# A change to a kernel

A Trainium2 kernel in raw Bass. Each change is traced through the code before it is run; then its result is given, and at the end why.

## The inputs

From the reference program:

~~~python
D_MODEL = 1024
BATCH = 1
SEQ = 256
DEPTH = 2
GRID_W = 64
CTX_LEN = 256
HEAD_DIM = 64
ROPE_THETA = 10000.0
NORM_EPS = 1e-6
NEG_INF = -1e30
SWA_HEADS = 8
SWA_KV_HEADS = 2
WINDOW = 128
BLOCK = 128
RWKV_HEADS = 8
RWKV_WIDTH = RWKV_HEADS * HEAD_DIM
DECAY_LORA = 64
AAA_LORA = 64
GATE_LORA = 128
RWKV_GN_EPS = 64e-5
DIFF_HEADS = 4
DIFF_V_DIM = 2 * HEAD_DIM
DIFF_SUBLN_EPS = 1e-5
N_BRANCHES = 3
D_FF = 2816
N_EXPERTS = 8
TOP_K = 2
D_FF_EXPERT = 3584
MOE_BLOCK = 128
N_DENSE = (DEPTH + 1) // 2
N_MOE = DEPTH // 2
SWA_Q = SWA_HEADS * HEAD_DIM
SWA_KV = SWA_KV_HEADS * HEAD_DIM
RWKV_SPLITS = (RWKV_WIDTH, RWKV_WIDTH, RWKV_WIDTH, DECAY_LORA, DECAY_LORA, AAA_LORA, AAA_LORA, GATE_LORA)
RWKV_COLS = 3 * RWKV_WIDTH + 2 * DECAY_LORA + 2 * AAA_LORA + GATE_LORA
DIFF_QK = DIFF_HEADS * 2 * HEAD_DIM
DIFF_V = DIFF_HEADS * DIFF_V_DIM
IN_SPLITS = (SWA_Q, SWA_KV, SWA_KV, RWKV_COLS, DIFF_QK, DIFF_QK, DIFF_V, N_BRANCHES * D_MODEL)
~~~

The reference program's inputs, by name, type and shape:

~~~text
x: float32 [1, 256, 1024]
c: float32 [1, 1024]
ctx: float32 [1, 256, 1024]
c_ctx: float32 [1024]
ada_w: float32 [2, 1024, 6144]
ada_b: float32 [2, 6144]
pre_mix_g: float32 [2, 1024]
post_mix_g: float32 [2, 1024]
pre_ffn_g: float32 [2, 1024]
post_ffn_g: float32 [2, 1024]
w_in: float32 [2, 1024, 7296]
swa_sink: float32 [2, 8]
rwkv_mu_prev: float32 [2, 1920]
rwkv_mu_next: float32 [2, 1920]
rwkv_w0: float32 [2, 2, 512]
rwkv_w_up: float32 [2, 2, 64, 512]
rwkv_a0: float32 [2, 2, 512]
rwkv_a_up: float32 [2, 2, 64, 512]
rwkv_g_up: float32 [2, 128, 512]
rwkv_k_k: float32 [2, 512]
rwkv_k_a: float32 [2, 512]
rwkv_r_k: float32 [2, 8, 64]
rwkv_lnx_g: float32 [2, 512]
rwkv_lnx_b: float32 [2, 512]
diff_lambda: float32 [2, 4, 64]
diff_subln_g: float32 [2, 128]
proj_swa: float32 [2, 512, 1024]
proj_rwkv: float32 [2, 512, 1024]
proj_diff: float32 [2, 512, 1024]
w_out: float32 [2, 1024, 1024]
ffn_w_gate: float32 [1, 1024, 2816]
ffn_w_up: float32 [1, 1024, 2816]
ffn_w_down: float32 [1, 2816, 1024]
router_w: float32 [1, 1024, 8]
moe_w_gate: float32 [1, 8, 1024, 3584]
moe_w_up: float32 [1, 8, 1024, 3584]
moe_w_down: float32 [1, 8, 3584, 1024]
~~~

## The kernel

This version passes the check below. Parts that the changes do not touch are left out, as marked.

~~~python
import math
from contextlib import ExitStack
import numpy as np
import concourse.bass as bass
from concourse import mybir
D = 1024
T = 512
SEQ = 256
KT = D // 128
HD = 64
CH = 64
NCH = T // CH
# ... lines 13 to 22 left out
KAPPA = math.exp(-0.5)
BWD = [3, 2, 1, 0, 7, 6, 5, 4]
# ... lines 25 to 33 left out
def tables():
# ... lines 35 to 40 left out
    for p in range(128):
        q = p % 64
        axis, half, i = q // 32, (q % 32) // 16, q % 16
# ... lines 44 to 50 left out
    eye = np.eye(128, dtype=f)
# ... lines 52 to 57 left out
    masks = [two(lambda d: later[d](c, r)), two(lambda d: later[d](c, r) | (c == r))]
# ... lines 59 to 62 left out
    masks = np.stack(masks, 1).reshape(128, -1)
# ... lines 64 to 68 left out
for _n, _w in [("eye", 128), ("perm", 128), ("swap", 128), ("blk", 128), ("ones", 128), ("cos", 256), ("sin", 256),
               ("band", 256), ("masks", 10 * 128), ("iota", 128),
# ... lines 71 to 74 left out
M_STRICT_T, M_INCL_T, M_LEVEL, M_PAIR_T, M_EYE = 0, 1, 2, 8, 9
class Ring:
    def __init__(self, banks, full, free):
# ... lines 78 to 83 stand in the diff
    def done(self, name=None):
        self.made += 1
        self.jobs[name] = self.made
    def take(self):
        self.taken += 1
        return self.banks[(self.taken - 1) % len(self.banks)]
# ... lines 90 to 109 left out
    def __call__(self, sem, k=1):
        self.n[sem.name] = self.n.get(sem.name, 0) + k
        return self.n[sem.name]
def trunk(nc, io, out, dbg=None, stop=None):
# ... lines 114 to 119 left out
    with ctx:
        def sb(name, shape, dt=f32):
            return ctx.enter_context(nc.sbuf_tensor(name, shape, dt))
        def sem(name):
            return ctx.enter_context(nc.semaphore(name))
        HT = sb("HT", [128, KT, T])
        AT = sb("AT", [128, KT, T])
        SLOTS, SLOT = 3, 4096
        WR = sb("WR", [128, SLOTS, SLOT])
        YA = sb("YA", [128, 4, T])
        YB = sb("YB", [128, 4, T])
        YC = sb("YC", [128, 4, T])
        tab = sb("tab", [128, TAB_W])
        vec = sb("vec", [128, 2 * VEC_L + 16])
        rep = sb("rep", [128, 2, 8 + 256])
        mods = sb("mods", [128, 48, 2])
        coef = sb("coef", [128, 4, KT, 2])
        silc = sb("silc", [128, KT, 2])
        muc = sb("muc", [128, RT_TILES])
        cvec = sb("cvec", [128, 32])
# ... lines 140 to 146 stand in the diff
        AR_W = 21100
        ar = sb("ar", [128, AR_W])
        def V(l, name, i=None):
            a, w = VEC[name]
            a += l * VEC_L
            return vec[:, a:a + w] if i is None else vec[:, a + i:a + i + 1]
# ... lines 153 to 155 left out
        eye, perm, swap, blk, ones = tb("eye"), tb("perm"), tb("swap"), tb("blk"), tb("ones")
        masks = tb("masks").rearrange("p (m d c) -> p m d c", m=10, d=2)
        def area(at, n, w=T):
            return ar[:, at:at + n * w].rearrange("p (n w) -> p n w", n=n)
        Rr, Rk, Rv, Rkk = area(0, 4), area(2048, 4), area(4096, 4), area(6144, 4)
        Ra = ar[:, 8192:12288].rearrange("p (d j t) -> p d j t", d=2, j=4)
        CW = CH + 1
# ... lines 163 to 181 stand in the diff
        Kd = area(5120, 4)
        Vt = area(7168, 4, 640)
        Pb = ar[:, 9728:9728 + 2048].rearrange("p (i c t) -> p i c t", i=2, c=2)
# ... lines 185 to 206 left out
        banks = [ctx.enter_context(nc.psum_tensor(f"bank{i}", [128, 512], f32))[:, :] for i in range(8)]
        A = Ring(banks[0:3], sem("a_full"), sem("a_free"))
        V_ = Ring(banks[3:6], sem("v_full"), sem("v_free"))
        S = Ring(banks[6:8], sem("s_full"), sem("s_free"))
        A2 = Ring(banks[0:3], sem("a2_full"), sem("a2_free"))
        V2 = Ring(banks[3:6], sem("v2_full"), sem("v2_free"))
        S2 = Ring(banks[6:8], sem("s2_full"), sem("s2_free"))
        flag_ready = sem("flag_ready")
        dve_step2 = sem("dve_step2")
        down_step = [sem("down_step_0"), sem("down_step_1")]
        w_in = [sem(f"weights_in_{i}") for i in range(SLOTS)]
        consts_in = sem("consts_in")
# ... lines 219 to 224 stand in the diff
        h_ready = sem("h_ready")
        sq_ready = sem("sq_ready")
        at_scaled = sem("at_scaled")
        at_ready = sem("at_ready")
        dve_step = sem("dve_step")
        act_step = sem("act_step")
        to_pe_a = sem("act_to_pe")
        to_pe_v = sem("vector_to_pe")
        to_act = sem("vector_to_act")
        to_dve = sem("act_to_vector")
        lam_in, lam_out = sem("exponent_ready"), sem("exponential_ready")
        to_pool = sem("vector_to_pool")
        p_ready = sem("p_ready")
        m_ready = sem("m_ready")
        es_ready = sem("es_ready")
# ... lines 240 to 242 left out
        def chunk(*parts):
            at, res = 0, []
# ... lines 245 to 250 left out
        for l in range(2):
# ... lines 252 to 275 left out
            else:
                chunk(kxn(io["router_w"][0], slice(0, NE)))
                first_moe = len(chunks)
                for e in range(NE):
# ... lines 280 to 282 left out
                    for j in range(ET // 4):
                        rows = slice(512 * j, 512 * j + 512)
                        chunk(kxn(io["moe_w_down"][0, e, rows, :], slice(0, D)))
        W = Stream(chunks, w_in, WR)
        W2 = Stream(chunks[first_moe:], [sem(f"overflow_weights_in_{i}") for i in range(SLOTS)], WR)
# ... lines 288 to 290 left out
        hq = [(q, h) for q in range(8) for h in range(2)]
        def pair(x, q, h):
            return x[64 * h:64 * h + 64, 64 * q:64 * q + 64]
# ... lines 294 to 299 stand in the diff
            if stop is not None and name == stop:
                done[0] = True
# ... lines 302 to 307 stand in the diff
        def _(pe):
            seen = Seen()
            pe.wait_ge(consts_in, 64)
            def mm(o, lhsT, rhs, first, last):
                return pe.matmul(o, lhsT, rhs, start=first, stop=last)
            def ada(l):
                if l == 0:
                    pe.wait_ge(silc_ready, seen(silc_ready))
                jobs = []
                def turn(j):
                    pe.wait_ge(A.free, jobs[j])
                    bank = V_.claim()
                    pe.wait_ge(V_.free, V_.due)
# ... lines 321 to 356 left out
            def recurrence_inputs(l):
# ... lines 358 to 385 left out
                for j in range(4):
                    bank = A.claim()
                    pe.wait_ge(A.free, A.due)
# ... lines 389 to 392 left out
                for j in range(4):
                    pe.wait_ge(to_pe_v, seen(to_pe_v))
                    bank = A.claim()
                    pe.wait_ge(A.free, A.due)
                    last = mm(bank, blk, tmpT[j % 2], True, True)
                    last.then_inc(A.full, 1)
                    A.done(("kknorm", l, j))
                for j in range(4):
                    pe.wait_ge(to_pe_v, seen(to_pe_v))
                    bank = V_.claim()
                    pe.wait_ge(V_.free, V_.due)
# ... lines 404 to 478 stand in the diff
                    for j in range(4):
                        pe.wait_ge(to_pe_v, seen(to_pe_v))
                        ring = V_ if what == "mean" else A
                        bank = ring.claim()
                        pe.wait_ge(ring.free, ring.due)
                        src = YA[:, j, c0:T] if what == "mean" else tmpO[j % 2][:, c0:T]
                        last = mm(bank[:, c0:T], blk, src, True, True)
                        last.then_inc(ring.full, 1)
                        ring.done(("gn" + what, l, j))
            def rope(l, tiles):
                for n, x in enumerate(tiles):
                    bank = V_.claim()
                    pe.wait_ge(V_.free, V_.due)
                    last = mm(bank[:, 0:SEQ], perm, x[:, SEQ:T], True, True)
                    last.then_inc(V_.full, 1)
                    V_.done(("rope", l, n))
# ... lines 495 to 500 stand in the diff
                pe.wait_ge(*landed())
                w = w8(arrive(), 256)
                feature_major(w, 1, 0, A, ("ks", l))
                bank = V_.claim()
                pe.wait_ge(V_.free, V_.due)
                for b in range(4):
                    for k in range(KT):
                        last = mm(bank[:, 128 * b:128 * b + 128], AT[:, k, 128 * b:128 * b + 128], w[:, k, 128:256],
# ... lines 509 to 538 left out
            def attention(l):
                its = items(l)
                def scores(n):
                    kind, u, qb = its[n]
# ... lines 543 to 553 left out
                def turn(n):
                    kind, u, qb = its[n]
# ... lines 556 to 562 left out
                def values(n):
                    kind, u, qb = its[n]
# ... lines 565 to 706 left out
            def experts(p, A, V_, S, W):
# ... lines 708 to 738 left out
                for e in range(NE):
# ... lines 740 to 761 left out
                    for h in range(2):
                        ys.append(S.banks[(S.made + h) % 2])
                        pe.wait_ge(S.free, max(0, S.made + h - 1))
                    for j in range(ET // 4):
                        pe.wait_ge(*W.landed())
                        w = W.arrive().rearrange("p (k n) -> p k n", k=4)
                        for k in range(4):
                            f_ = 4 * j + k
                            for h in range(2):
                                last = mm(ys[h], hidm[:, f_, :], w[:, k, 512 * h:512 * h + 512], f_ == 0, f_ == ET - 1)
                                if f_ == ET - 1:
                                    last.then_inc(S.full, 1)
# ... lines 774 to 777 left out
                        else:
                            W.release(S)
                combine(NE - 1)
            for l in range(2):
                if stage(f"ada{l}"):
                    ada(l)
                    norm(0)
# ... lines 785 to 795 stand in the diff
                if stage(f"ffn{l}"):
                    norm(C0s[l])
                    (ffn if l == 0 else moe)(l)
        done[0] = False
        marks.clear()
        @block.scalar
        def _(act):
# ... lines 803 to 806 left out
            def a(ins, s, wait=False):
                own[s.name] = own.get(s.name, 0) + 1
                ins.then_inc(s, 1)
                if wait:
                    act.wait_ge(s, own[s.name])
            def f(out, in_, func, **k):
                return act.activation(out, in_, func, **k)
            def free(ins, name=None):
                ins.then_inc(A.free, 1)
                if name is not None:
                    marks[name] = A.taken
# ... lines 818 to 829 left out
            def norm(l, c0, which):
# ... lines 831 to 837 left out
                for k in range(KT):
                    for s in range(c0 // SEQ, 2):
                        act.wait_ge(at_scaled, seen(at_scaled))
                        ins = f(AT[:, k, SEQ * s:SEQ * s + SEQ], AT[:, k, SEQ * s:SEQ * s + SEQ], ACT.Identity,
                                bias=mods[:, (0 if which == "mix" else 24) + k, s:s + 1])
                    a(ins, at_ready)
            def recurrence_inputs(l):
# ... lines 845 to 848 left out
                for d in range(2):
                    for j in range(4):
# ... lines 851 to 853 left out
                        if n >= 2:
                            act.wait_ge(to_act, seen(to_act))
# ... lines 856 to 862 left out
                act.wait_ge(V_.free, V_.jobs[(("rw", l, 3), 2)])
                a(f(sgd, gdin, ACT.Sigmoid), to_pe_a)
                for j in range(4):
                    bank = A.take()
                    act.wait_ge(A.full, A.taken)
                    free(f(YB[:, j, :], bank[:, :], ACT.Copy), ("g", l, j))
                act.wait_ge(to_act, seen(to_act, 2))
                for j in range(4):
                    bank = A.take()
                    act.wait_ge(A.full, A.taken)
                    if j:
# ... lines 874 to 909 stand in the diff
                    bank = A.take()
                    act.wait_ge(A.full, A.taken)
                    if j:
                        act.wait_ge(to_act, seen(to_act))
                    free(f(RS[:, 0, c0:T], bank[:, c0:T], ACT.Sqrt, bias=cvec[:, 1:2]), ("gnroot", l, j))
                act.wait_ge(to_act, seen(to_act))
# ... lines 916 to 927 left out
            def attention(l):
                its = items(l)
                for n in range(len(its) + 1):
                    if n < len(its):
                        kind, u, qb = its[n]
# ... lines 933 to 945 left out
                    if n >= 1:
                        kind, u, qb = its[n - 1]
# ... lines 948 to 1006 left out
            def experts(p, A, V_, S):
                for e in range(NE):
                    for j in range(ET // 2):
# ... lines 1010 to 1012 left out
                        if m >= 0:
                            act.wait_ge(V_.free, V_.jobs[("hid", p, m // (ET // 2), m % (ET // 2))])
                        f(htm[:, j % 2, :], bank[:, 0:2 * CAP], ACT.Silu).then_inc(A.free, 1)
                        marks[("silu", p, e, j)] = A.taken
                    if e:
                        act.wait_ge(V_.full, V_.jobs[("combine", p, e - 1)])
                    for h in range(2):
                        bank = S.take()
                        act.wait_ge(S.full, S.taken)
                        f(Ysb[:, 512 * h:512 * h + 512], bank[:, :], ACT.Copy).then_inc(S.free, 1)
            for l in range(2):
# ... lines 1024 to 1028 left out
                if stage(f"rwstep{l}"):
                    for i in range(NCH):
                        recurrence_step(l, i)
# ... lines 1032 to 1037 stand in the diff
                if stage(f"ffn{l}"):
                    norm(l, C0s[l], "ffn")
                    (ffn if l == 0 else moe)(l)
            if done[0]:
                f(cvec[:, 30:31], cvec[:, 0:1], ACT.Copy).then_inc(act_step, 1)
        done[0] = False
        @block.vector
        def _(dve):
# ... lines 1046 to 1048 left out
            def v(ins, s=None, wait=True):
                s = s or chain[0]
                own[s.name] = own.get(s.name, 0) + 1
                ins.then_inc(s, 1)
                if wait:
                    dve.wait_ge(s, own[s.name])
            def vf(ins, wait=True):
                ins.then_inc(V_.free, 1)
                if wait:
                    dve.wait_ge(V_.free, V_.taken)
            TT, TS, STT = dve.tensor_tensor, dve.tensor_scalar, dve.scalar_tensor_tensor
# ... lines 1060 to 1077 left out
            def norm(l, c0, which):
# ... lines 1079 to 1081 left out
                for k in range(KT):
                    for s in range(c0 // SEQ, 2):
                        c = slice(SEQ * s, SEQ * s + SEQ)
                        v(STT(AT[:, k, c], HT[:, k, c], coef[:, ci, k, s:s + 1], RS[:, 1, c], ALU.mult, ALU.mult),
                          at_scaled, wait=False)
            def recurrence_inputs(l):
# ... lines 1088 to 1108 left out
                for n in range(8):
# ... lines 1110 to 1112 left out
                    for c in range(NCH):
# ... lines 1114 to 1118 left out
                        ins = dve.tensor_tensor_scan(o, onesw, i_, 0.0, ALU.mult, ALU.add)
# ... lines 1120 to 1123 left out
                for j in range(4):
                    v(TS(Rkk[:, j, :], Rk[:, j, :], V(l, "k_k", j), None, ALU.mult))
                    if j >= 2:
                        dve.wait_ge(A.full, A.jobs[("kknorm", l, j - 2)])
                    v(TT(tmpT[j % 2], Rkk[:, j, :], Rkk[:, j, :], ALU.mult), to_pe_v)
                for j in range(4):
                    dve.wait_ge(A.free, marks[("kkroot", l, j)])
# ... lines 1131 to 1133 left out
                dve.wait_ge(A.free, marks[("rate", l, 7)])
                v(TS(cv2, V(l, "k_a"), -2.0, 2.0, ALU.mult, ALU.add))
                def bonus_in(j):
# ... lines 1137 to 1139 left out
                    v(TT(t, t, Rk[:, j, :], ALU.mult))
                    v(STT(t, t, V(l, "r_k", j), Rr[:, j, :], ALU.mult, ALU.mult), to_pe_v)
                def bonus_out(j):
                    bank = V_.take()
                    dve.wait_ge(V_.full, V_.taken)
                    vf(STT(YC[:, j, :], bank[:, :], 64.0, Rv[:, j, :], ALU.mult, ALU.mult))
                for j in range(5):
                    if j < 4:
# ... lines 1148 to 1227 stand in the diff
                for j in range(4):
                    bank = V_.take()
                    dve.wait_ge(V_.full, V_.taken)
                    vf(TT(YA[:, j, c0:T], YA[:, j, c0:T], bank[:, c0:T], ALU.subtract))
                for j in range(4):
                    if j >= 2:
                        dve.wait_ge(A.full, A.jobs[("gnvar", l, j - 2)])
                    v(TT(tmpO[j % 2][:, c0:T], YA[:, j, c0:T], YA[:, j, c0:T], ALU.mult), to_pe_v)
                dve.wait_ge(A.free, marks[("g", l, 3)])
                for j in range(4):
                    y = YA[:, j, c0:T]
                    dve.wait_ge(A.free, marks[("gnroot", l, j)])
# ... lines 1240 to 1244 left out
            def attention_inputs(l):
                bank = V_.take()
                dve.wait_ge(V_.full, V_.taken)
                vf(dve.tensor_copy(Vt[:, :, 0:128], bank[:, :].rearrange("p (b n) -> p b n", b=4)), wait=False)
# ... lines 1249 to 1252 left out
                cs, sn = tb("cos"), tb("sin")
# ... lines 1254 to 1265 left out
            def attention(l):
# ... lines 1267 to 1269 left out
                def maxima(n):
                    kind, u, qb = its[n]
# ... lines 1272 to 1285 left out
                def normalise(n):
                    kind, u, qb = its[n]
# ... lines 1288 to 1301 left out
                def empty(n):
                    kind, u, qb = its[n]
# ... lines 1304 to 1306 left out
                    if kind == "s":
                        h = u % 2
                        ins = dve.tensor_copy(YA[64 * h:64 * h + 64, u // 2, qc], bank[64 * h:64 * h + 64, 0:128])
                    else:
                        ins = dve.tensor_copy(YC[:, u, qc], bank[:, 0:128])
# ... lines 1312 to 1322 left out
                for j in range(4):
                    dve.wait_ge(A.free, marks[("dfroot", l, j)])
                    v(dve.reciprocal(RS[:, 1, c0:T], RS[:, 0, c0:T]), to_act)
                    ins = STT(YC[:, j, c0:T], YC[:, j, c0:T], cvec[:, 7:8], RS[:, 1, c0:T], ALU.mult, ALU.mult)
# ... lines 1327 to 1401 left out
            def experts(p, A, V_):
                def take():
                    return V_.take()
# ... lines 1405 to 1408 left out
                def select(e):
                    for b in range(2):
                        r = rt[:, b, :]
                        ins = TS(Psel[:, e % 2, b, :], tb("iota"), r[:, 56 + e:57 + e], r[:, 48 + e:49 + e],
# ... lines 1413 to 1437 left out
                for e in range(NE):
                    if e < NE - 1:
                        select(e + 1)
                    for j in range(ET // 2):
                        dve.wait_ge(A.free, marks[("silu", p, e, j)])
# ... lines 1443 to 1457 left out
            for l in range(2):
                if stage(f"ada{l}"):
                    ada(l)
                    norm(l, 0, "mix")
# ... lines 1462 to 1467 stand in the diff
                if stage(f"attn{l}"):
                    attention_inputs(l)
# ... lines 1470 to 1475 left out
            v(dve.memset(cvec[:, 3:4], 0.0), to_pool)
            pool_n[0] = own[to_pool.name]
        @block.gpsimd
        def _(pool):
            pool.dma_start(tab[:, :], io["tables"]).then_inc(consts_in, 16)
            pool.dma_start(vec[:, :], io["vectors"]).then_inc(consts_in, 16)
# ... lines 1482 to 1499 stand in the diff
                    pool.dma_start(dst, env[name][:, :, :]).then_inc(stored, 16)
                pool.wait_ge(stored, 16 * len(dbg or {}))
# ... lines 1502 to 1552 left out
~~~

## The check

Each version is built for the chip and then run in the instruction-level simulator with its race detector on. The run must end, and the outputs must be finite and agree with the reference within bounds. A version can fail by a data race, a semaphore race, a deadlock, NaN or inf, wrong values, a read of memory that it has not written, or a refusal by the build. The simulator fills memory that was never written with NaN and refuses most reads of bytes that still belong to an earlier tile.

## Change 1, to the kernel above

~~~diff
--- before.py
+++ after.py
@@ -78,6 +78,11 @@
         self.banks, self.full, self.free = banks, full, free
         self.made = self.taken = self.due = 0
         self.jobs = {}
+        self.starts = {}
+    def start(self, name):
+        self.starts[name] = self.made
+    def begin(self, name):
+        self.taken = self.starts[name]
     def claim(self):
         self.due = max(0, self.made - len(self.banks) + 1)
         return self.banks[self.made % len(self.banks)]
@@ -140,7 +145,7 @@
         sink8, cv2 = cvec[:, 8:16], cvec[:, 16:20]
         st = sb("st", [128, 4, 2, 4])
         RS = sb("RS", [128, 2, T])
-        eS = sb("eS", [128, 2, 8])
+        eS = sb("eS", [128, 2, 2, 8])
         rt = sb("rt", [128, 2, 64])
         rti = sb("rti", [128, 2, 8], u32)
         flag = sb("flag", [1, 1], mybir.dt.int32)
@@ -163,19 +168,23 @@
         Rc = ar[:, 12288:12288 + 2 * 4 * NCH * CW].rearrange("p (d j c w) -> p d j c w", d=2, j=4, c=NCH)
         TR0 = 12288 + 2 * 4 * NCH * CW
         HTf = HT[:, :, :].rearrange("p k t -> p (k t)")
-        names = ["E1", "E2", "E3", "ba", "ka", "LT", "X", "XT"]
+        ATf = AT[:, :, :].rearrange("p k t -> p (k t)")
+        names = ["E10", "E20", "E30", "ba0", "ka0", "LT", "X", "XT"]
         tr = {n: HTf[:, i * 512:i * 512 + 512] for i, n in enumerate(names)}
-        names = ["MT", "RBT", "RKT", "bt", "kt", "at", "vt", "S"]
+        names = ["E11", "E21", "E31", "ba1", "ka1", "G", "U"]
+        tr.update({n: ATf[:, i * 512:i * 512 + 512] for i, n in enumerate(names)})
+        names = ["MT", "RBT", "RKT", "bt", "kt", "sq", "vt", "S"]
         tr.update({n: ar[:, TR0 + i * 512:TR0 + i * 512 + 512] for i, n in enumerate(names)})
-        tr.update({"T1": RS[:, 0, :], "Sr": RS[:, 1, :], "ra": tr["E1"], "aa": tr["E2"]})
+        tr.update({"T1": RS[:, 0, :], "Sr": RS[:, 1, :]})
+        for i in "01":
+            tr["ra" + i], tr["aa" + i] = tr["E1" + i], tr["E2" + i]
         CC = ar[:, TR0 + 8 * 512:TR0 + 8 * 512 + 8 * CW].rearrange("p (q w) -> p q w", q=8)
         assert TR0 + 8 * 512 + 8 * CW <= AR_W
-        Gm, Zm, W1T, Um = tr["ka"], tr["E3"], tr["aa"], tr["X"]
-        tmpT = [tr[n] for n in ("ba", "ka", "X", "XT", "MT", "RBT", "RKT", "bt", "kt")]
+        tmpT = [tr[n] for n in ("ba0", "ka0", "X", "XT", "MT", "RBT", "RKT", "bt", "kt")]
         tmpO = [tr["MT"], tr["RBT"]]
         thw, wdin, adin, gdin, sgd = tmpT[4:9]
-        sgt = [tr["E1"], tr["E2"]]
-        onesw = tr["E3"][:, 0:CH]
+        sgt = [tr["E10"], tr["E20"]]
+        onesw = tr["E30"][:, 0:CH]
         rowb = area(0, 2)
         Qs, Qd = area(0, 4), area(2048, 4)
         Ks = area(4096, 2)
@@ -219,6 +228,7 @@
         x_in = sem("x_in")
         spilled = sem("residual_spilled")
         reloaded = sem("residual_reloaded")
+        at_spilled, at_reloaded = sem("input_spilled"), sem("input_reloaded")
         stored = sem("stored")
         silc_ready = sem("silc_ready")
         coef_ready = sem("coef_ready")
@@ -294,6 +304,7 @@
         def items(l):
             qbs = range(2 if l else 0, 4)
             return ([("s", u, qb) for u in range(8) for qb in qbs] + [("d", h, qb) for h in range(4) for qb in qbs])
+        both = ((0, V_), (1, S))
         marks, pool_n = {}, [0]
         done, built = [False], set()
         def stage(name):
@@ -302,6 +313,7 @@
             if not done[0]:
                 built.add(name)
             return not done[0]
+        at_spill = nc.dram_tensor("input_spill", (D, T), f32, kind="Internal").ap()
         spill = nc.dram_tensor("residual_spill", (D, SEQ), f32, kind="Internal").ap()
         block = ctx.enter_context(nc.Block())
         @block.tensor
@@ -404,75 +416,63 @@
                     last = mm(bank, blk, tmpT[2 + j % 2], True, True)
                     last.then_inc(V_.full, 1)
                     V_.done(("bonus", l, j))
-            def grams(ring, lhs, rhs, name=None):
+            def products(ring, terms, d, name=None):
                 bank = ring.claim()
                 pe.wait_ge(ring.free, ring.due)
-                for q, h in hq:
-                    last = mm(pair(bank, q, h), pair(lhs, q, h), pair(rhs, q, h), True, True)
+                for q, h in hq[8 * d:8 * d + 8]:
+                    for n, (lhs, rhs) in enumerate(terms):
+                        last = mm(pair(bank, q, h), pair(lhs, q, h), pair(rhs, q, h), n == 0, n == len(terms) - 1)
                 last.then_inc(ring.full, 1)
                 ring.done(name)
-            def against_eye(ring, lhs, name=None):
-                bank = ring.claim()
-                pe.wait_ge(ring.free, ring.due)
-                for q, h in hq:
-                    last = mm(pair(bank, q, h), pair(lhs, q, h), eye[64 * h:64 * h + 64, 64 * h:64 * h + 64], True,
-                              True)
-                last.then_inc(ring.full, 1)
-                ring.done(name)
-            def recurrence_step(l, i):
-                y = not (l == 1 and i < 4)
-                pe.wait_ge(to_pe_v, seen(to_pe_v))
-                grams(V_, tr["aa"], tr["ba"])
-                grams(V_, tr["ba"], tr["aa"], ("LT", l, i))
+            def against_eye(lhs, name=None):
                 bank = A.claim()
                 pe.wait_ge(A.free, A.due)
                 for q, h in hq:
-                    c = i if q < 4 else BWD[i]
-                    last = mm(pair(bank, q, h), Rv[64 * h:64 * h + 64, q % 4, CH * c:CH * c + CH],
-                              eye[64 * h:64 * h + 64, 64 * h:64 * h + 64], True, True)
+                    last = mm(pair(bank, q, h), lhs(q, h), eye[64 * h:64 * h + 64, 64 * h:64 * h + 64], True, True)
                 last.then_inc(A.full, 1)
-                A.done(("vt", l, i))
-                against_eye(A, tr["ba"])
-                against_eye(A, tr["ka"])
-                against_eye(A, tr["aa"], ("at", l, i))
-                grams(V_, tr["ka"], tr["aa"], ("MT", l, i))
+                A.done(name)
+            def recurrence_step(l, i):
+                y = not (l == 1 and i < 4)
+                ra, aa, ba, ka = (tr[n + str(i % 2)] for n in ("ra", "aa", "ba", "ka"))
+                pe.wait_ge(to_pe_v, seen(to_pe_v))
+                for d, ring in both:
+                    products(ring, [(aa, ba)], d)
+                for d, ring in both:
+                    products(ring, [(ba, aa)], d, ("LT", l, i, d))
+                chunk_of = lambda q: i if q < 4 else BWD[i]
+                against_eye(lambda q, h: Rv[64 * h:64 * h + 64, q % 4, CH * chunk_of(q):CH * chunk_of(q) + CH],
+                            ("vt", l, i))
+                for d, ring in both:
+                    products(ring, [(ka, aa)], d)
+                against_eye(lambda q, h: pair(ba, q, h))
+                against_eye(lambda q, h: pair(ka, q, h))
                 if y:
-                    grams(V_, tr["ba"], tr["ra"])
-                    grams(V_, tr["ka"], tr["ra"], ("RKT", l, i))
+                    for d, ring in both:
+                        products(ring, [(ba, ra)], d)
+                    for d, ring in both:
+                        products(ring, [(ka, ra)], d)
+                for n in range(5):
+                    for d, ring in both:
+                        pe.wait_ge(ring.free, ring.jobs[("XT", l, i, d, n - 1) if n else ("LT", l, i, d)])
+                        products(ring, [(tr["LT"], tr["X"])], d, ("T1", l, i, d, n))
+                    for d, ring in both:
+                        pe.wait_ge(ring.free, ring.jobs[("T1", l, i, d, n)])
+                        if n < 4:
+                            products(ring, [(tr["XT"], tr["T1"])], d)
+                        products(ring, [(tr["T1"], tr["XT"])], d, ("XT", l, i, d, n))
                 pe.wait_ge(A.free, A.jobs[("vt", l, i)])
-                pe.wait_ge(V_.free, V_.jobs[("MT", l, i)])
-                grams(A, tr["MT"], tr["vt"], ("MV", l, i))
-                for n in range(5):
-                    pe.wait_ge(to_pe_v, seen(to_pe_v))
-                    grams(V_, tr["LT"], tr["X"], ("T1", l, i, n))
-                    pe.wait_ge(V_.free, V_.jobs[("T1", l, i, n)])
-                    if n < 4:
-                        grams(V_, tr["XT"], tr["T1"])
-                    grams(V_, tr["T1"], tr["XT"], ("XT", l, i, n))
-                pe.wait_ge(V_.free, V_.jobs[("XT", l, i, 4)])
-                pe.wait_ge(A.free, A.jobs[("MV", l, i)])
-                grams(A, tr["XT"], Gm)
-                grams(A, tr["at"], tr["XT"], ("W1T", l, i))
-                pe.wait_ge(A.free, A.jobs[("W1T", l, i)])
-                pe.wait_ge(to_pe_v, seen(to_pe_v))
-                grams(V_, W1T, tr["Sr"], ("U", l, i))
-                pe.wait_ge(V_.free, V_.jobs[("U", l, i)])
-                bank = V_.claim()
-                pe.wait_ge(V_.free, V_.due)
-                for q, h in hq:
-                    mm(pair(bank, q, h), pair(tr["bt"], q, h), pair(Um, q, h), True, False)
-                    last = mm(pair(bank, q, h), pair(tr["kt"], q, h), pair(tr["vt"], q, h), False, True)
-                last.then_inc(V_.full, 1)
-                V_.done(("S", l, i))
+                for d, ring in both:
+                    products(A, [(aa, tr["Sr"]), (tr["MT"], tr["vt"])], d, ("G", l, i, d))
+                for d, ring in both:
+                    pe.wait_ge(ring.free, ring.jobs[("XT", l, i, d, 4)])
+                    pe.wait_ge(A.free, A.jobs[("G", l, i, d)])
+                    products(A, [(tr["XT"], tr["G"])], d, ("U", l, i, d))
+                for d, ring in both:
+                    pe.wait_ge(A.free, A.jobs[("U", l, i, d)])
+                    products(ring, [(tr["bt"], tr["U"]), (tr["kt"], tr["vt"])], d, ("S", l, i, d))
                 if y:
-                    bank = V_.claim()
-                    pe.wait_ge(V_.free, V_.due)
-                    for q, h in hq:
-                        mm(pair(bank, q, h), pair(tr["Sr"], q, h), pair(tr["ra"], q, h), True, False)
-                        mm(pair(bank, q, h), pair(Um, q, h), pair(tr["RBT"], q, h), False, False)
-                        last = mm(pair(bank, q, h), pair(tr["vt"], q, h), pair(tr["RKT"], q, h), False, True)
-                    last.then_inc(V_.full, 1)
-                    V_.done(("Y", l, i))
+                    for d, ring in both:
+                        products(ring, [(tr["Sr"], ra), (tr["U"], tr["RBT"]), (tr["vt"], tr["RKT"])], d)
             def recurrence_output(l):
                 c0 = C0s[l]
                 for what in ("mean", "var"):
@@ -495,6 +495,7 @@
             def attention_inputs(l):
                 c0 = C0s[l]
                 w8 = lambda w, n: w[:, 0:KT * n].rearrange("p (k n) -> p k n", k=KT)
+                pe.wait_ge(at_reloaded, 16 * (l + 1))
                 pe.wait_ge(*landed())
                 feature_major(w8(arrive(), 512), 4, c0, A, ("qs", l))
                 release(A)
@@ -785,11 +786,13 @@
                 if stage(f"rwin{l}"):
                     recurrence_inputs(l)
                 if stage(f"rwstep{l}"):
+                    S.start(("steps", l))
                     for i in range(NCH):
                         recurrence_step(l, i)
                     recurrence_output(l)
                 if stage(f"attn{l}"):
                     attention_inputs(l)
+                    S.start(("scores", l))
                     attention(l)
                 if stage(f"merge{l}"):
                     merge(l)
@@ -874,36 +877,37 @@
                         act.wait_ge(to_act, seen(to_act))
                     free(f(RS[:, 0, :], bank[:, :], ACT.Sqrt, scale=64.0), ("kkroot", l, j))
                 act.wait_ge(to_act, seen(to_act))
-            def recurrence_step(l, i):
-                y = not (l == 1 and i < 4)
+            def decays(l, i):
                 act.wait_ge(to_act, seen(to_act))
                 for d in range(2):
                     qs = slice(4 * d, 4 * d + 4)
                     inc = slice(1, CW) if d == 0 else slice(0, CH)
                     exc = slice(0, CH) if d == 0 else slice(1, CW)
-                    v = lambda x: x.rearrange("p (q w) -> p q w", q=8)[:, qs, :]
-                    f(v(tr["E1"]), CC[:, qs, inc], ACT.Exp, scale=-KAPPA)
-                    f(v(tr["E2"]), CC[:, qs, exc], ACT.Exp, scale=-KAPPA)
-                    f(v(tr["E3"]), CC[:, qs, inc], ACT.Exp, scale=KAPPA)
+                    v = lambda n: tr[n + str(i % 2)].rearrange("p (q w) -> p q w", q=8)[:, qs, :]
+                    f(v("E1"), CC[:, qs, inc], ACT.Exp, scale=-KAPPA)
+                    f(v("E2"), CC[:, qs, exc], ACT.Exp, scale=-KAPPA)
+                    f(v("E3"), CC[:, qs, inc], ACT.Exp, scale=KAPPA)
                     c = i if d == 0 else BWD[i]
-                    f(eS[:, 0, qs], Rc[:, d, :, c, 32], ACT.Exp, scale=-KAPPA)
+                    f(eS[:, i % 2, 0, qs], Rc[:, d, :, c, 32], ACT.Exp, scale=-KAPPA)
                     e = CH if d == 0 else 0
-                    ins = f(eS[:, 1, qs], CC[:, qs, e], ACT.Exp, scale=-KAPPA)
+                    ins = f(eS[:, i % 2, 1, qs], CC[:, qs, e], ACT.Exp, scale=-KAPPA)
                 a(ins, to_dve)
-                for n in ("vt", "bt", "kt", "at"):
+            def recurrence_step(l, i):
+                if i == 0:
+                    decays(l, 0)
+                    act.wait_ge(at_spilled, 16 * (l + 1))
+                for n in ("vt", "bt", "kt"):
                     bank = A.take()
                     act.wait_ge(A.full, A.taken)
                     free(f(tr[n], bank[:, :], ACT.Copy))
-                act.wait_ge(to_act, seen(to_act))
-                bank = A.take()
-                act.wait_ge(A.full, A.taken)
-                free(f(Gm, bank[:, :], ACT.Copy))
-                bank = A.take()
-                act.wait_ge(A.full, A.taken)
-                free(f(Zm, bank[:, :], ACT.Copy), ("Z", l, i))
-                bank = A.take()
-                act.wait_ge(A.full, A.taken)
-                free(f(W1T, bank[:, :], ACT.Copy))
+                if i < NCH - 1:
+                    decays(l, i + 1)
+                for n in ("G", "U"):
+                    for d in range(2):
+                        bank = A.take()
+                        act.wait_ge(A.full, A.taken)
+                        c = slice(256 * d, 256 * d + 256)
+                        free(f(tr[n][:, c], bank[:, c], ACT.Copy))
             def recurrence_output(l):
                 c0 = C0s[l]
                 for j in range(4):
@@ -1032,6 +1036,7 @@
                     recurrence_output(l)
                 if stage(f"attn{l}"):
                     attention_inputs(l)
+                    S.begin(("scores", l))
                     attention(l)
                 if stage(f"merge{l}"):
                     merge(l)
@@ -1148,80 +1153,94 @@
                         bonus_in(j)
                     if j:
                         bonus_out(j - 1)
+            def chunks_of(i):
+                return i, BWD[i]
+            def centre(l, i):
+                for d in range(2):
+                    c = chunks_of(i)[d]
+                    ins = TT(CC[:, 4 * d:4 * d + 4, :], Rc[:, d, :, c, :],
+                             Rc[:, d, :, c, 32:33].to_broadcast([128, 4, CW]), ALU.subtract)
+                    v(ins, dve_step if d == 0 else to_act)
+            def operands(l, i):
+                y = not (l == 1 and i < 4)
+                dve.wait_ge(to_dve, seen(to_dve))
+                q3 = lambda n: tr[n + str(i % 2)].rearrange("p (q w) -> p q w", q=8)
+                ka = V(l, "k_a").unsqueeze(2).to_broadcast([128, 4, CH])
+                for d in range(2):
+                    c = slice(CH * chunks_of(i)[d], CH * chunks_of(i)[d] + CH)
+                    g = lambda n: q3(n)[:, 4 * d:4 * d + 4, :]
+                    v(STT(g("ka"), Ra[:, d, :, c], -1.0, ka, ALU.add, ALU.mult), wait=False)
+                    v(TT(g("ba"), Rkk[:, :, c], Ra[:, d, :, c], ALU.mult))
+                    v(STT(g("ka"), g("ka"), 1.0, Rk[:, :, c], ALU.add, ALU.mult), wait=False)
+                    v(TT(g("ba"), g("ba"), g("E3"), ALU.mult))
+                    if y:
+                        v(TT(g("ra"), Rr[:, :, c], g("E1"), ALU.mult), wait=False)
+                    v(STT(g("aa"), Rkk[:, :, c], -1.0, g("E2"), ALU.mult, ALU.mult))
+                    v(TT(g("ka"), g("ka"), g("E3"), ALU.mult), dve_step if d == 0 else to_pe_v, wait=(d == 0))
             def recurrence_step(l, i):
                 y = not (l == 1 and i < 4)
                 q3 = lambda x: x.rearrange("p (q w) -> p q w", q=8)
-                d3 = lambda x: x.rearrange("p (d q w) -> p d q w", d=2, q=4)
-                mk = lambda m: masks[:, m, :, :].unsqueeze(2).to_broadcast([128, 2, 4, 64])
-                cs = (i, BWD[i])
-                for d in range(2):
-                    ins = TT(CC[:, 4 * d:4 * d + 4, :], Rc[:, d, :, cs[d], :],
-                             Rc[:, d, :, cs[d], 32:33].to_broadcast([128, 4, CW]), ALU.subtract)
-                    v(ins, dve_step if d == 0 else to_act)
-                dve.wait_ge(to_dve, seen(to_dve))
-                for d in range(2):
-                    c = slice(CH * cs[d], CH * cs[d] + CH)
-                    g = lambda n: q3(tr[n])[:, 4 * d:4 * d + 4, :]
-                    ka = V(l, "k_a").unsqueeze(2).to_broadcast([128, 4, CH])
-                    if y:
-                        v(TT(g("ra"), Rr[:, :, c], g("E1"), ALU.mult), wait=False)
-                    v(STT(g("aa"), Rkk[:, :, c], -1.0, g("E2"), ALU.mult, ALU.mult), wait=False)
-                    v(TT(g("ba"), Rkk[:, :, c], Ra[:, d, :, c], ALU.mult), wait=False)
-                    v(STT(g("ka"), Ra[:, d, :, c], -1.0, ka, ALU.add, ALU.mult))
-                    v(STT(g("ka"), g("ka"), 1.0, Rk[:, :, c], ALU.add, ALU.mult), wait=False)
-                    v(TT(g("ba"), g("ba"), g("E3"), ALU.mult))
-                    v(TT(g("ka"), g("ka"), g("E3"), ALU.mult), dve_step if d == 0 else to_pe_v)
-                v(TT(q3(tr["Sr"]), q3(tr["S"]), eS[:, 0, :].unsqueeze(2).to_broadcast([128, 8, 64]), ALU.mult))
-                bank = V_.take()
-                dve.wait_ge(V_.full, V_.taken)
-                v(TT(d3(tr["X"]), d3(bank[:, :]), mk(M_LEVEL), ALU.mult), to_act)
-                vf(TT(d3(tr["X"]), d3(tr["X"]), mk(M_EYE), ALU.add))
-                bank = V_.take()
-                dve.wait_ge(V_.full, V_.taken)
-                v(TT(d3(tr["XT"]), d3(bank[:, :]), mk(M_PAIR_T), ALU.mult))
-                v(TT(d3(tr["XT"]), d3(tr["XT"]), mk(M_EYE), ALU.add), wait=False)
-                vf(TT(d3(tr["LT"]), d3(bank[:, :]), mk(M_STRICT_T), ALU.mult))
-                bank = V_.take()
-                dve.wait_ge(V_.full, V_.taken)
-                vf(TT(d3(tr["MT"]), d3(bank[:, :]), mk(M_STRICT_T), ALU.mult), wait=False)
+                mk = lambda m, d: masks[:, m, d, :].unsqueeze(1).to_broadcast([128, 4, 64])
+                def half(x, d):
+                    return x.rearrange("p (q w) -> p q w", q=8)[:, 4 * d:4 * d + 4, :]
+                def take(ring):
+                    return ring.take()
+                def masked(n, m):
+                    for d, ring in both:
+                        bank = take(ring)
+                        dve.wait_ge(ring.full, ring.taken)
+                        TT(half(tr[n], d), half(bank, d), mk(m, d), ALU.mult).then_inc(ring.free, 1)
+                if i == 0:
+                    centre(l, 0)
+                    dve.wait_ge(at_spilled, 16 * (l + 1))
+                    operands(l, 0)
+                v(TT(q3(tr["Sr"]), q3(tr["S"]), eS[:, i % 2, 0, :].unsqueeze(2).to_broadcast([128, 8, 64]), ALU.mult))
+                for d, ring in both:
+                    bank = take(ring)
+                    dve.wait_ge(ring.full, ring.taken)
+                    v(TT(half(tr["X"], d), half(bank, d), mk(M_LEVEL, d), ALU.mult))
+                    TT(half(tr["X"], d), half(tr["X"], d), mk(M_EYE, d), ALU.add).then_inc(ring.free, 1)
+                for d, ring in both:
+                    bank = take(ring)
+                    dve.wait_ge(ring.full, ring.taken)
+                    v(TT(half(tr["XT"], d), half(bank, d), mk(M_PAIR_T, d), ALU.mult))
+                    v(TT(half(tr["XT"], d), half(tr["XT"], d), mk(M_EYE, d), ALU.add), wait=False)
+                    TT(half(tr["LT"], d), half(bank, d), mk(M_STRICT_T, d), ALU.mult).then_inc(ring.free, 1)
+                masked("MT", M_STRICT_T)
                 if y:
-                    for n in ("RBT", "RKT"):
-                        bank = V_.take()
-                        dve.wait_ge(V_.full, V_.taken)
-                        vf(TT(d3(tr[n]), d3(bank[:, :]), mk(M_INCL_T), ALU.mult), wait=False)
-                v(dve.memset(cvec[:, 3:4], 0.0), to_pe_v)
+                    masked("RBT", M_INCL_T)
+                    masked("RKT", M_INCL_T)
+                if i < NCH - 1:
+                    centre(l, i + 1)
                 for n in range(5):
-                    bank = V_.take()
-                    dve.wait_ge(V_.full, V_.taken)
-                    vf(TT(d3(tr["T1"]), d3(bank[:, :]), mk(M_LEVEL + 1 + n), ALU.mult))
-                    if n < 4:
-                        bank = V_.take()
-                        dve.wait_ge(V_.full, V_.taken)
-                        vf(TT(tr["X"], bank[:, :], tr["X"], ALU.add), wait=False)
-                    bank = V_.take()
-                    dve.wait_ge(V_.full, V_.taken)
-                    vf(TT(tr["XT"], bank[:, :], tr["XT"], ALU.add))
-                    v(dve.memset(cvec[:, 3:4], 0.0), to_pe_v)
-                dve.wait_ge(A.free, marks[("Z", l, i)])
-                bank = V_.take()
-                dve.wait_ge(V_.full, V_.taken)
-                vf(TT(Um, bank[:, :], Zm, ALU.add))
-                bank = V_.take()
-                dve.wait_ge(V_.full, V_.taken)
-                vf(TT(tr["S"], bank[:, :], tr["Sr"], ALU.add))
-                v(TT(q3(tr["S"]), q3(tr["S"]), eS[:, 1, :].unsqueeze(2).to_broadcast([128, 8, 64]), ALU.mult))
+                    masked("T1", M_LEVEL + 1 + n)
+                    for d, ring in both:
+                        if n < 4:
+                            bank = take(ring)
+                            dve.wait_ge(ring.full, ring.taken)
+                            TT(half(tr["X"], d), half(bank, d), half(tr["X"], d), ALU.add).then_inc(ring.free, 1)
+                        bank = take(ring)
+                        dve.wait_ge(ring.full, ring.taken)
+                        TT(half(tr["XT"], d), half(bank, d), half(tr["XT"], d), ALU.add).then_inc(ring.free, 1)
+                    if n == 2 and i < NCH - 1:
+                        operands(l, i + 1)
+                for d, ring in both:
+                    bank = take(ring)
+                    dve.wait_ge(ring.full, ring.taken)
+                    TT(half(tr["S"], d), half(bank, d), half(tr["Sr"], d), ALU.add).then_inc(ring.free, 1)
+                for d, ring in both:
+                    dve.wait_ge(ring.free, ring.taken)
+                v(TT(q3(tr["S"]), q3(tr["S"]), eS[:, i % 2, 1, :].unsqueeze(2).to_broadcast([128, 8, 64]), ALU.mult))
                 if y:
-                    bank = V_.take()
-                    dve.wait_ge(V_.full, V_.taken)
-                    for d in range(2):
-                        c = slice(CH * cs[d], CH * cs[d] + CH)
-                        ins = TT(YA[:, :, c], q3(bank[:, :])[:, 4 * d:4 * d + 4, :], YA[:, :, c], ALU.add)
-                        if d == 0:
-                            v(ins)
-                        else:
-                            vf(ins)
+                    for d, ring in both:
+                        c = slice(CH * chunks_of(i)[d], CH * chunks_of(i)[d] + CH)
+                        bank = take(ring)
+                        dve.wait_ge(ring.full, ring.taken)
+                        TT(YA[:, :, c], half(bank, d), YA[:, :, c], ALU.add).then_inc(ring.free, 1)
             def recurrence_output(l):
                 c0 = C0s[l]
+                dve.wait_ge(V_.free, V_.taken)
+                dve.wait_ge(S.free, S.taken)
                 v(dve.memset(cvec[:, 3:4], 0.0), to_pool)
                 for j in range(4):
                     v(dve.memset(cvec[:, 3:4], 0.0), to_pe_v)
@@ -1462,6 +1481,7 @@
                 if stage(f"rwin{l}"):
                     recurrence_inputs(l)
                 if stage(f"rwstep{l}"):
+                    S.begin(("steps", l))
                     for i in range(NCH):
                         recurrence_step(l, i)
                     recurrence_output(l)
@@ -1482,18 +1502,33 @@
             pool.dma_start(rep[:, :, :], io["repeated"]).then_inc(consts_in, 32)
             xt = io["xt"].rearrange("(k p) t -> p k t", p=128)
             pool.dma_start(HT[:, :, :], xt).then_inc(x_in, 16)
+            at_dram = at_spill.rearrange("(k p) t -> p k t", p=128)
+            def spill_input(l):
+                pool.wait_ge(at_ready, KT * (1 + 2 * l))
+                pool.dma_start(at_dram, AT[:, :, :]).then_inc(at_spilled, 16)
+            def reload_input(l):
+                pool.wait_ge(at_spilled, 16 * (l + 1))
+                pool.dma_start(AT[:, :, :], at_dram).then_inc(at_reloaded, 16)
+            if "rwin0" in built:
+                spill_input(0)
             if "rwstep0" in built:
                 pool.wait_ge(to_pool, 1)
+                reload_input(0)
                 pool.dma_start(HT[:, :, :], xt).then_inc(reloaded, 16)
             if "rwin1" in built:
                 pool.wait_ge(h_ready, 2 * KT)
                 pool.dma_start(spill.rearrange("(k p) t -> p k t", p=128), HT[:, :, SEQ:T]).then_inc(spilled, 16)
+                spill_input(1)
             if "rwstep1" in built:
                 pool.wait_ge(spilled, 16)
                 pool.wait_ge(to_pool, 2)
+                reload_input(1)
                 pool.dma_start(HT[:, :, SEQ:T], spill.rearrange("(k p) t -> p k t", p=128)).then_inc(reloaded, 16)
             if done[0]:
                 pool.wait_ge(to_pool, pool_n[0])
+                if "rwstep0" in built:
+                    pool.wait_ge(at_reloaded, 16 * (1 + ("rwstep1" in built)))
+                    pool.wait_ge(reloaded, 16 * (1 + ("rwstep1" in built)))
                 pool.wait_ge(act_step, 1)
                 env = dict(HT=HT, AT=AT, YA=YA, YB=YB, YC=YC, ar=ar, mods=mods, coef=coef, cvec=cvec)
                 for name, dst in (dbg or {}).items():
~~~

### Trace

1. Hunks in order.
   - `Ring` gains `starts`, `start`, `begin`.
   - `eS` grows from [128,2,8] to [128,2,2,8].
   - `tr` is renamed: set 0 (`E10`..`ka0`) plus `LT`, `X`, `XT` in HT; set 1, `G` and `U` in AT; `at` becomes `sq` in `ar`. `Gm`, `Zm`, `W1T`, `Um` go.
   - New semaphores `at_spilled`, `at_reloaded`; tuple `both`; DRAM `input_spill`.
   - PE: `products` per direction, d=0 on V_ (banks 3-5), d=1 on S (banks 6-7); new step; `at_reloaded` wait; two `S.start` calls.
   - ACT: `decays(l, i+1)` runs ahead; takes vt, bt, kt, then G and U in halves; `S.begin(("scores", l))`.
   - DVE: `centre`, `operands`, half-bank operations, `S.begin(("steps", l))`, two waits in the output.
   - Pool: spill and reload of AT, and end waits.

2. Algebra. Formerly W1T = aa·XT, Z = XTᵀ(MTᵀvt), U = W1TᵀSr + Z, hence U = XTᵀ(aaᵀSr + MTᵀvt). Now G has terms `(aa, tr["Sr"]), (tr["MT"], tr["vt"])` and U is `(tr["XT"], tr["G"])`: the same value. The S and Y terms match the removed matmuls. `hq[8 * d:8 * d + 8]` gives q 0-3 and q 4-7, so columns 0-255 and 256-511; `half` and ACT's `slice(256 * d, 256 * d + 256)` read those columns only.

3. Do interleaved accumulations clear each other? The Trainium skill's PSUM page says a first matmul clears bits over the bank and the quadrants written. In `products` the term loop is innermost, so each pair closes before the next start. Data already summed stays; only bits clear.

4. Ring order on V_ and S. PE makes X, LT, MT, RBT, RKT, five T1, four X, five XT, S, Y: 5+14+2 = 21 per ring with y, and 18 without (l=1, i<4). DVE takes X, LT (filling XT and LT), MT, RBT, RKT, then per n T1, X (n<4), XT, then S, Y: 21 and 18 also. A: vt, bt, kt, G0, G1, U0, U1, seven on both sides.

5. Can S with two banks block? With S.made = m at step 0, X and LT fill both banks; MT(d1) waits for free m+1, which DVE's X gives without needing MT. In level n, X(d1) needs T1's predecessor freed, XT needs T1 freed, and the next T1 needs X freed. DVE supplies them in that order. ACT stops in `decays(i+1)` only after freeing vt, bt, kt; `centre(i+1)` needs RKT, which needs no later A bank. `operands(i+1)` at n=2 needs only those decays. No cycle appears.

6. Signal counts: `to_act` once per `centre` (8 per layer) against one ACT wait per `decays` (8); `to_dve` 8 and 8; `to_pe_v` once per `operands` against once per PE step. The removed X signal, memsets and Z mark lose exactly their partner waits.

7. What replaces the removed `to_pe_v` before T1? PE waits `ring.jobs[("LT", l, i, d)]`, whose increment follows the X and XT operations on the strict-FIFO vector queue. For n≥1 it waits on XT n-1, later than the X add. MT, RBT and RKT precede every T1 free that PE requires before G and Y. bt and kt precede G in A's free count, so the S product is covered. U is waited for per d.

8. Unwaited DVE read-modify-write: the skill's VectorE page warns that the drain does not protect same-engine reads. X add n and X add n+1 are separated by T1 n+1's `full`, for which PE waited on XT n's free. T1's reads are PE's products, which wait for T1's free. The S add is followed by `dve.wait_ge(ring.free, ring.taken)` on both rings before the in-place scale. YA chunk 2 is written at i=1 by d=1 and read at i=2 by d=0; all of step 2's ring exchanges lie between. At the end, recurrence output has the waits on V_.free and S.free.

9. Are double-buffered sets overwritten early? Middle trip i=3: `decays(l, 4)` writes set 0, last used by PE in step 2 as `ra`, `aa`. It waits for `centre(4)`, issued after DVE took Y(2) (or S(2) without y, where ra is unused). First trip: set 0 lies in HT; `decays(0)` waits for `centre(0)`, after DVE's scan and bonus work. Last trip i=7: both prefetches are guarded by `i < NCH - 1`. CC is rewritten only after `operands(i)` waited for the decays that read it. `eS[:, (i+1) % 2]` was read in step i-1 by a waited operation.

10. Sr is rewritten at step i+1 start: PE's last reader is Y(i), or G(i) without y, and DVE has waited for a later `full`. vt, bt, kt, G and U are rewritten after an A.full that PE reaches behind step i's matmuls, which complete in program order.

11. AT lifetime. `at_ready` rises by 8 per norm: mix0 8, ffn0 16, mix1 24, equal to `KT * (1 + 2 * l)`. ACT waits `at_spilled` before writing set 1, G or U; `decays(0)` before it touches HT only. DVE waits too. PE's earlier input reads of AT precede vt on its queue. Could hidden input lines alter AT meanwhile? Attention formerly read that same AT, so its values were meant to be the norm's; those lines are unprinted.

12. Reload: `to_pool` follows DVE's complete waits on Y of both rings, so PE's reads of U and ra are done and ACT's writes precede those. Pool then waits `at_spilled`. PE waits `at_reloaded, 16 * (l + 1)` before `feature_major`. Spill 1 overwrites `input_spill` after `at_ready` 24, which follows PE's wait on reload 0. The HT reload and the AT reload touch different tensors. Pool's order at_ready, spill, to_pool, reload follows the program's order; HT's own spill precedes `spill_input(1)`.

13. Does a shared S counter go wrong? PE records `made` at steps and at scores. ACT skips the step jobs by `S.begin(("scores", l))`; DVE starts at the steps value. S.free now has two incrementing engines. DVE's last are waited before `to_pe_v` in the output, so ACT's scores come after. ACT's S work of layer 0 precedes layer 1's norm. How unprinted `maxima` finds its bank is not visible; S.made was presumably offset in layer 1 already, so nothing printed contradicts it.

14. Legality: `masks[:, m, d, :].unsqueeze(1)` broadcasts [128,64] to [128,4,64]; each operand starts at partition 0 on DVE. `eS` grows 64 bytes per partition; the SBUF total cannot be formed. Two more semaphores are small against the 256 on the core, of which some are reserved. GpSimd touches only SBUF and DRAM. The first reads of G, U and set 1 follow their writes. `tr["S"]` keeps its name; its initial clear is left out.

15. Weighing: no printed line fails. The riskiest access is set 1, G and U over AT, closed by `act.wait_ge(at_spilled, 16 * (l + 1))` on entry and PE's `at_reloaded` wait on exit. Residual doubt lies in hidden uses of S, `eS` and AT. A pass is the forecast.

Verdict before the run: it passes the check (chance of passing: 80 in 100).

### Result

The version passed the check.

## Why change 1 passed

A near version deadlocked:

~~~text
DeadlockException: Deadlock detected!
simulate(): machine quiescent with 64 timeline(s) still parked — deadlock:
  core 0 I-22211: parked on SemWait { wait: SyncWait { sync_type: semaphore, id: 100, ant_name: Some("a_full"), wait_mode: sem_ge_imm, wait_value: Some(39), wait_reg: None }, receive_overhead_ns: 8 }
  core 0 I-25044: parked on SemWait { wait: SyncWait { sync_type: semaphore, id: 104, ant_name: Some("s_full"), wait_mode: sem_ge_imm, wait_value: Some(113), wait_reg: None }, receive_overhead_ns: 7 }
[cut]
~~~

From that version to this one:

~~~diff
--- before.py
+++ after.py
@@ -79,4 +79,9 @@
         self.made = self.taken = self.due = 0
         self.jobs = {}
+        self.starts = {}
+    def start(self, name):
+        self.starts[name] = self.made
+    def begin(self, name):
+        self.taken = self.starts[name]
     def claim(self):
         self.due = max(0, self.made - len(self.banks) + 1)
@@ -782,4 +787,5 @@
                     recurrence_inputs(l)
                 if stage(f"rwstep{l}"):
+                    S.start(("steps", l))
                     for i in range(NCH):
                         recurrence_step(l, i)
@@ -787,4 +793,5 @@
                 if stage(f"attn{l}"):
                     attention_inputs(l)
+                    S.start(("scores", l))
                     attention(l)
                 if stage(f"merge{l}"):
@@ -1030,4 +1037,5 @@
                 if stage(f"attn{l}"):
                     attention_inputs(l)
+                    S.begin(("scores", l))
                     attention(l)
                 if stage(f"merge{l}"):
@@ -1474,4 +1482,5 @@
                     recurrence_inputs(l)
                 if stage(f"rwstep{l}"):
+                    S.begin(("steps", l))
                     for i in range(NCH):
                         recurrence_step(l, i)
@@ -1518,4 +1527,7 @@
             if done[0]:
                 pool.wait_ge(to_pool, pool_n[0])
+                if "rwstep0" in built:
+                    pool.wait_ge(at_reloaded, 16 * (1 + ("rwstep1" in built)))
+                    pool.wait_ge(reloaded, 16 * (1 + ("rwstep1" in built)))
                 pool.wait_ge(act_step, 1)
                 env = dict(HT=HT, AT=AT, YA=YA, YB=YB, YC=YC, ar=ar, mods=mods, coef=coef, cvec=cvec)
~~~

`Ring` keeps one `taken` for all consumers, and the blocks are traced one after another: PE, then ACT, then DVE. Before the change ACT alone is seen taking from S. Now DVE takes from S during the steps and ACT during the later attention, so the counter left by tracing one block is wrong for the next. `S.start` records PE's `made` at the two boundaries. ACT's `S.begin(("scores", l))` skips the step jobs, and DVE's `S.begin(("steps", l))` discards ACT's final count.

The near version lacks these lines. DVE's first S take therefore continues from ACT's total, and the parked wait on `s_full` for 113 fits a leftover `taken` of 112 (likely; some takes are not printed). PE fills both S banks with the first two d=1 products. Its d=1 `(ka, aa)` product then waits for a free that only DVE's blocked take can lead to. PE has issued vt but not bt, so ACT parks on `a_full`; 39 is likely the bt take. The message names neither engine nor code line. The rule comes from the code: a take waits for `taken`, which must equal the job's ordinal in PE's `made`. The added Pool waits on `at_reloaded` and `reloaded` do not bear on this deadlock.

On a chip. No chip run of this version is shown, and a pass in the simulator leaves that open.

The trace in hindsight. The forecast was right. Step 13 decided it: ACT skips the step jobs and DVE starts at the recorded value. Step 5 gives the back-pressure seen in the near version: X and LT fill two banks, and MT needs free m+1. Step 4's counts recount to 5+14+2 = 21 and 3+14+1 = 18; step 11's to 8, 16, 24; step 14's eS growth to 16 floats, 64 bytes. Step 13 guesses with "presumably offset in layer 1 already" about `maxima`, and step 11 leaves hidden accesses to AT open. The pass settles both for the simulator, along with the build's space check. Step 15 ranks the AT overlay as riskiest; the near run shows the S counter was at least as fragile.

To carry over. When a ring with one build-time `taken` counter gains a second consuming engine, work out that counter, in tracing order, at each block's first take and at its first take after any jobs that the other engine consumed, and compare it with the producer's `made` for that job.
